# A change to a kernel

A Trainium2 kernel in Tile. Each change is traced through the code before it is run; then its result is given, and at the end why.

## The inputs

From the reference program:

~~~python
D_MODEL = 1024
BATCH = 1
SEQ = 1024
DEPTH = 1
N_ATT_HEADS = 4
ATT_DK = 64
ATT_DV = 2 * ATT_DK
ATT_QK_W = N_ATT_HEADS * 2 * ATT_DK
ATT_V_W = N_ATT_HEADS * ATT_DV
Q_BLOCK = 128
CHUNK = 128
SGU_GROUPS = 4
SGU_GROUP_DIM = 128
SGU_W = SGU_GROUPS * SGU_GROUP_DIM
IN_W = 2 * ATT_QK_W + ATT_V_W + 2 * SGU_W
BRANCH_W = ATT_V_W + SGU_W
N_EXPERTS = 16
CAP_FACTOR = 2
D_FF_EXPERT = 2048
EPS = 1e-6
kernel_name = "hybrid_diffattn_sgu_ec_moe_encoder"
_drawn_inputs = setup_inputs
def setup_inputs(seed: int = 0) -> dict:
    key = jax.random.key(seed)
    ks = jax.random.split(key, 24)
    f32 = jnp.float32
    L, D = DEPTH, D_MODEL
    nrm = lambda k, shape, scale: jax.random.normal(k, shape, f32) * scale
    return {
        "x": jax.random.normal(ks[0], (BATCH, SEQ, D), f32),
        "norm_mix_g": 1.0 + nrm(ks[1], (L, D), 0.02),
        "w_in": nrm(ks[2], (L, D, IN_W), D ** -0.5),
        "w_gate": nrm(ks[3], (L, D, 2 * D), D ** -0.5),
        "b_gate": nrm(ks[4], (L, 2 * D), 0.02),
        "lam_q1": nrm(ks[5], (L, ATT_DK), 0.1),
        "lam_k1": nrm(ks[6], (L, ATT_DK), 0.1),
        "lam_q2": nrm(ks[7], (L, ATT_DK), 0.1),
        "lam_k2": nrm(ks[8], (L, ATT_DK), 0.1),
        "subln_g": 1.0 + nrm(ks[9], (L, ATT_DV), 0.02),
        "sgu_ln_g": 1.0 + nrm(ks[10], (L, SGU_W), 0.02),
        "sgu_ln_b": nrm(ks[11], (L, SGU_W), 0.02),
        "sgu_w": nrm(ks[12], (L, SGU_GROUPS, CHUNK, CHUNK), CHUNK ** -0.5),
        "sgu_b": 1.0 + nrm(ks[13], (L, SGU_GROUPS, CHUNK), 0.02),
        "w_branch": nrm(ks[14], (L, BRANCH_W, D), (BRANCH_W // 2) ** -0.5),
        "w_out": nrm(ks[15], (L, D, D), D ** -0.5),
        "norm_ffn_g": 1.0 + nrm(ks[16], (L, D), 0.02),
        "w_router": nrm(ks[17], (L, D, N_EXPERTS), D ** -0.5),
        "w_e_gate": nrm(ks[18], (L, N_EXPERTS, D, D_FF_EXPERT), D ** -0.5),
        "w_e_up": nrm(ks[19], (L, N_EXPERTS, D, D_FF_EXPERT), D ** -0.5),
        "w_e_down": nrm(ks[20], (L, N_EXPERTS, D_FF_EXPERT, D), D_FF_EXPERT ** -0.5),
        "final_norm_g": 1.0 + nrm(ks[21], (D,), 0.02),
    }
def setup_inputs(seed=0):
    import zlib
    import numpy as np
    out = dict(_drawn_inputs(seed))
    spreads = {}
    factors = {'b_gate': 8.0,
     'lam_q1': 8.0,
     'lam_k2': 3.091,
     'subln_g': 5.011,
     'sgu_ln_g': 6.726,
     'sgu_ln_b': 7.367,
     'sgu_b': 7.644,
     'norm_ffn_g': 4.49,
     'final_norm_g': 2.749}
    for name, (base, spread) in spreads.items():
        noise = np.random.default_rng([zlib.crc32(name.encode()), seed]).standard_normal(out[name].shape)
        drawn = base * np.exp(spread * noise) if base else spread * noise
        out[name] = __import__('jax').numpy.asarray(drawn.astype(out[name].dtype))
    for name, factor in factors.items():
        out[name] = (out[name] * factor).astype(out[name].dtype)
    return out
~~~

## The kernel

This version passes the check below. Lines that stand in the diff are not repeated here, as marked.

~~~python
import math
from contextlib import ExitStack
import concourse.bass as bass
import concourse.tile as tile
from concourse import mybir
from concourse._compat import with_exitstack
F32 = mybir.dt.float32
F32R = mybir.dt.float32r
BF = mybir.dt.bfloat16
I32 = mybir.dt.int32
AF = mybir.ActivationFunctionType
OP = mybir.AluOpType
AX = mybir.AxisListType
S, D = 1024, 1024
H = 4
# ... lines 16 to 22 stand in the diff
    return ap.bitcast(F32)
@with_exitstack
def block_kernel(ctx, tc, x, wpre, wexp, cols, rows, sguw, out):
    nc = tc.nc
    ctx.enter_context(tc.manual_schedule())
# ... lines 28 to 57 stand in the diff
            state["load"] += 1
        while state["split"] <= min(i + sa, NPIECE - 1):
            split(state["split"])
            state["split"] += 1
    def take(i):
        return hi.pop(i), lo.pop(i)
    colt = cst.tile([128, 33 + 128], F32, name="colt")
    nc.gpsimd.dma_start(colt, cols)
    g_mix, b_gate, g_sub, g_ffn = colt[:, 0:8], colt[:, 8:24], colt[:, 24:25], colt[:, 25:33]
    w_r = colt[:, 33:161].rearrange("p (k e) -> p k e", k=8)
    ramp = cst.tile([128, 128], F32, name="ramp")
    nc.gpsimd.iota(ramp, pattern=[[1, 128]], base=0, channel_multiplier=-1,
                   allow_small_or_imprecise_dtypes=True)
    ident = cst.tile([128, 128], F32, name="ident")
    nc.vector.tensor_scalar(ident, ramp, 0.0, None, op0=OP.is_equal)
    tri = cst.tile([128, 128], BF, name="tri")
    nc.vector.tensor_scalar(tri, ramp, 0.0, None, op0=OP.is_ge)
    ones_b = cst.tile([128, 128], BF, name="ones_b")
    nc.vector.memset(ones_b, 1.0)
    ones_f = cst.tile([128, 128], F32, name="ones_f")
    nc.vector.memset(ones_f, 1.0)
    slots_f = cst.tile([128, 128], F32, name="slots_f")
    nc.gpsimd.iota(slots_f, pattern=[[1, 128]], base=1, channel_multiplier=0,
                   allow_small_or_imprecise_dtypes=True)
    stat = cst.tile([128, 8, 8], F32, name="stat")
    acc_d = drm.tile([S, D], F32, name="acc_d")
    h2_d = drm.tile([S, D], F32, name="h2_d")
    gate_d = drm.tile([16, 128, 1024], F32, name="gate_d")
    stk_d = drm.tile([10, 128, 1024], F32R, name="stk_d")
    def bcast_row(t, lo_, n):
        nc.gpsimd.dma_start(t, bass.AP(tensor=rows.tensor, offset=rows.offset + lo_, ap=[[0, 128], [1, n]]))
    def rstd_of(dst, ssq, n, eng=None):
        nc.vector.tensor_scalar(dst, ssq, 1.0 / n, EPS, op0=OP.mult, op1=OP.add)
        nc.vector.reciprocal(dst, dst)
        nc.scalar.activation(dst, dst, AF.Sqrt)
    xt = []
    for t in range(8):
        v = slot([128, 1024], F32, "x")
        nc.sync.dma_start(v, x[t * 128:(t + 1) * 128, :])
# ... lines 97 to 116 stand in the diff
                nc.tensor.transpose(p[:, j * 128:(j + 1) * 128], xt[4 * n + j][:, k * 128:(k + 1) * 128], ident)
            h_, l_ = hT[k][0][:, n * 512:(n + 1) * 512], hT[k][1][:, n * 512:(n + 1) * 512]
            nc.scalar.activation(h_, p, AF.Copy, scale=g_mix[:, k:k + 1])
            nc.vector.scalar_tensor_tensor(l_, p, g_mix[:, k:k + 1], f32(h_), op0=OP.mult, op1=OP.subtract)
    def gemm_t(p, w, rh, halves=(0, 1), cut=lambda w, k: w[:, k * 128:(k + 1) * 128], nk=8):
        wh, wl = w
        for ns in (halves if isinstance(halves[0], tuple) else (halves,)):
            for k in range(nk):
                rhh, rhl = rh[k]
                for a, b, first, last in ((wh, rhh, k == 0, False), (wh, rhl, False, False),
                                          (wl, rhh, False, k == nk - 1)):
                    for n in ns:
                        mm(p[:, n * 512:(n + 1) * 512], cut(a, k), b[:, n * 512:(n + 1) * 512],
                           start=first, stop=last)
    def gemm_n(p, lhs, ws):
        for k in range(8):
            lh, ll = lhs(k)
            wh, wl = ws[k // 2]
            wh, wl = wh[:, (k % 2) * 512:(k % 2 + 1) * 512], wl[:, (k % 2) * 512:(k % 2 + 1) * 512]
# ... lines 136 to 155 stand in the diff
        p = pbig("psn")
        v = slot([128, 2, 512], F32, "sn")
        for j in range(2):
            t = 2 * tp + j
            gemm_n(p[:, j * 512:(j + 1) * 512], col_tok(t), ws)
            nc.scalar.activation(v[:, j], p[:, j * 512:(j + 1) * 512], AF.Gelu, accum_out=stat[:, 2, t:t + 1])
            nc.vector.tensor_scalar(stat[:, 3, t:t + 1], stat[:, 2, t:t + 1], -1.0 / 512, None, op0=OP.mult)
            nc.vector.tensor_scalar(v[:, j], v[:, j], stat[:, 3, t:t + 1], None, op0=OP.add)
            jk = slot([128, 512], F32, "junk")
            nc.scalar.activation(jk, v[:, j], AF.Square, accum_out=stat[:, 4, t:t + 1])
        sn.append(v)
    ws = None
    rstd_of(stat[:, 5, :], stat[:, 4, :], 512)
    for t in range(8):
        v = sn[t // 2][:, t % 2]
        nc.vector.scalar_tensor_tensor(v, v, stat[:, 5, t:t + 1], lng[:, 0], op0=OP.mult, op1=OP.mult)
        nc.vector.tensor_add(v, v, lng[:, 1])
    lam = cst.tile([128, 4], F32, name="lam")
    lj = cst.tile([128, 64], F32, name="lj")
    for j in range(2):
        o = 512 + 128 * j
        nc.vector.scalar_tensor_tensor(lj, sgub[:, o:o + 64], 1.0, sgub[:, o + 64:o + 128], op0=OP.mult,
                                       op1=OP.mult, accum_out=lam[:, j:j + 1])
    def gate_block(b):
        advance(PG + b, SA, RA)
        p = pbig("pg")
        gemm_t(p, take(PG + b), hT)
        g = slot([128, 1024], F32, "gst")
        nc.scalar.activation(g, p, AF.Sigmoid, bias=b_gate[:, b:b + 1])
        nc.gpsimd.dma_start(gate_d[b], g)
    for b in range(2):
        gate_block(b)
    bT = uT
    for g in range(4):
        p = pbig("pz")
        for c in range(8):
            mm(p[:, c * 128:(c + 1) * 128], sn[c // 2][:, c % 2, g * 128:(g + 1) * 128], swt[:, g, :],
               start=True, stop=True)
        z = slot([128, 8, 128], F32, "z")
        nc.vector.tensor_tensor(z, p.rearrange("p (c t) -> p c t", c=8),
                                sgub[:, None, g * 128:(g + 1) * 128].to_broadcast([128, 8, 128]), op=OP.add)
        nc.vector.tensor_mul(uT[g], uT[g], z.rearrange("p c t -> p (c t)"))
    for b in range(2, 16):
        gate_block(b)
# ... lines 200 to 206 stand in the diff
        p = pbig("pv")
        for j in range(2):
            gemm_n(p[:, j * 512:(j + 1) * 512], col_tok(2 * tp + j), ws)
        vh, vl = slot([128, 2, 512], F32R, "vh"), slot([128, 2, 512], F32R, "vl")
        pr = p.rearrange("p (a c) -> p a c", a=2)
        nc.scalar.activation(vh, pr, AF.Copy)
        nc.vector.tensor_sub(vl, pr, f32(vh))
        vv.append((vh, vl))
    ws = None
    stk = {}
    for h in range(H):
        Q = [slot([128, 1024], F32R, f"Q{c}") for c in range(2)]
        K = [slot([128, 1024], F32R, f"K{c}") for c in range(2)]
        LQ = slot([128, 1024], F32R, "LQ")
        LK = slot([128, 1024], F32R, "LK")
        for j, (dst, lw, sc) in enumerate(((Q, LQ, 0.125), (K, LK, 1.0))):
            advance(PQK + 2 * h + j, SA, RA)
            p = pbig("pqk")
            gemm_t(p, take(PQK + 2 * h + j), hT)
            for c in range(2):
                r, o = slice(64 * c, 64 * c + 64), slice(64 - 64 * c, 128 - 64 * c)
                nc.scalar.activation(dst[c][r], p[r], AF.Copy, scale=sc)
                nc.vector.scalar_tensor_tensor(lw[r], p[r], sc, f32(dst[c][r]), op0=OP.mult, op1=OP.subtract)
                nc.gpsimd.dma_start(dst[c][o], dst[c][r] if j == 0 else lw[r])
        st = [Q[0], Q[1], K[0], K[1], LQ]
        if h >= 2:
            for j in range(5):
                nc.gpsimd.dma_start(stk_d[(h - 2) * 5 + j], st[j])
# ... lines 235 to 255 stand in the diff
            r = slice(64 * c, 64 * c + 64)
            qs = slice(qt * 128, qt * 128 + 128)
            for n in range(2):
# ... lines 259 to 321 stand in the diff
        nc.scalar.activation(bh, bT[g], AF.Copy)
        nc.vector.tensor_sub(bl, bT[g], f32(bh))
        bhl.append((bh, bl))
    bT = uT = None
# ... lines 326 to 342 stand in the diff
    def gate_in(b):
        g = slot([128, 1024], F32, "gin")
        nc.sync.dma_start(g, gate_d[b])
        return g
    mx = []
    for dt in range(8):
        if dt % 2 == 0:
            advance(PBS + dt // 2, SA, RA)
            w = take(PBS + dt // 2)
        m = gate_in(8 + dt)
        p = pbig("pys")
        gemm_t(p, w, bhl, nk=4, cut=lambda w, k, o=(dt % 2) * 512: w[:, o + k * 128:o + (k + 1) * 128])
        nc.vector.tensor_mul(m, m, p)
        mx.append(m)
        if dt % 2 == 0:
            subln(dt // 2)
    oT = bhl = None
    mT = []
    for dt in range(8):
        if dt % 2 == 0:
            advance(PBA + dt // 2, SA, RA)
            w = take(PBA + dt // 2)
        ga = gate_in(dt)
        p = pbig("pya")
        gemm_t(p, w, ahl, nk=4, cut=lambda w, k, o=(dt % 2) * 512: w[:, o + k * 128:o + (k + 1) * 128])
        nc.vector.tensor_mul(ga, ga, p)
        nc.vector.tensor_add(ga, ga, mx[dt])
        mx[dt] = None
        mh, ml = slot([128, 1024], F32R, "mh"), slot([128, 1024], F32R, "ml")
        nc.scalar.activation(mh, ga, AF.Copy)
        nc.vector.tensor_sub(ml, ga, f32(mh))
        mT.append((mh, ml))
    ahl = None
    gfb = slot([128, 1024], F32, "gfb")
    bcast_row(gfb, 1792, 1024)
    wr = cst.tile([128, 8, 16], F32, name="wr")
# ... lines 379 to 384 stand in the diff
    def sorted_list(src):
        dst = sml.tile([16, 128], F32, name="srt", bufs=2)
        cur = src
        for r in range(16):
            nc.vector.max(dst[:, 8 * r:8 * r + 8], cur)
            if r < 15:
                nx = sml.tile([16, 128], F32, name="srw", bufs=2)
                nc.vector.match_replace(nx, dst[:, 8 * r:8 * r + 8], cur, -3.0e38)
                cur = nx
        return dst
    def bitonic(m):
        d = 64
        while d:
            nx = sml.tile([16, 128], F32, name="bit", bufs=3)
            a = m.rearrange("p (b two d) -> p b two d", two=2, d=d)
            b = nx.rearrange("p (b two d) -> p b two d", two=2, d=d)
            nc.vector.tensor_tensor(b[:, :, 0], a[:, :, 0], a[:, :, 1], op=OP.max)
            nc.vector.tensor_tensor(b[:, :, 1], a[:, :, 0], a[:, :, 1], op=OP.min)
# ... lines 403 to 409 stand in the diff
        ts = slice(t * 128, t * 128 + 128)
        for k in range(8):
            (mh, ml), (wh, wl) = mT[k], wo[k]
            for a, b, f, l in ((mh, wh, k == 0, False), (mh, wl, False, False), (ml, wh, False, k == 7)):
                for n in range(2):
# ... lines 415 to 432 stand in the diff
        nc.vector.tensor_reduce(rs[:, 2:3], pl, axis=AX.X, op=OP.max)
        nc.vector.scalar_tensor_tensor(rs[:, 3:4], rs[:, 2:3], -1.0, rs[:, 1:2], op0=OP.mult, op1=OP.mult)
# ... lines 435 to 440 stand in the diff
        row = sml.tile([16, 128], F32, name="row", bufs=2)
        nc.vector.tensor_scalar(row, pt, sg, None, op0=OP.mult)
        srt = sorted_list(row)
        if t == 0:
            topv = srt
        else:
            m = sml.tile([16, 128], F32, name="bit", bufs=3)
            nc.vector.scalar_tensor_tensor(m, srt, -1.0, topv, op0=OP.mult, op1=OP.max)
            if t < 7:
# ... lines 450 to 456 stand in the diff
    nc.vector.tensor_copy(thb, pth)
    thbb = thb[:, None, :].to_broadcast([128, 8, 16])
    gt = cst.tile([128, 8, 16], BF, name="gt")
    eq = cst.tile([128, 8, 16], BF, name="eq")
    nc.vector.tensor_tensor(eq, aff, thbb, op=OP.is_equal)
    nc.vector.tensor_tensor(gt, aff, thbb, op=OP.is_gt)
    def prefix(p, m, last):
        mm(p, tri, m, start=True, stop=False)
        for t in range(1, 8):
            mm(p[:, t:, :], ones_b, m[:, t - 1:t, :].to_broadcast([128, 8 - t, 16]), start=False,
               stop=last and t == 7)
    pc = psml("pc", (128, 8, 16))
    prefix(pc, eq, False)
    for t in range(8):
        mm(pc, ones_b, gt[:, t:t + 1, :].to_broadcast([128, 8, 16]), start=False, stop=(t == 7))
    sel = cst.tile([128, 8, 16], BF, name="sel")
    nc.vector.scalar_tensor_tensor(sel, pc, float(CAP), eq, op0=OP.is_le, op1=OP.mult)
    nc.vector.tensor_add(sel, sel, gt)
    pc2 = psml("pc2", (128, 8, 16))
    prefix(pc2, sel, True)
    slotm = cst.tile([128, 8, 16], F32, name="slotm")
    nc.vector.tensor_tensor(slotm, pc2, sel, op=OP.mult)
    aux = cst.tile([128, 8, 16, 5], BF, name="aux")
    tmp = cst.tile([128, 8, 16], F32, name="auxt")
    nc.gpsimd.iota(aux[:, :, :, 0], pattern=[[1, 8], [0, 16]], base=0, channel_multiplier=0,
                   allow_small_or_imprecise_dtypes=True)
    nc.gpsimd.iota(aux[:, :, :, 1], pattern=[[0, 8], [0, 16]], base=0, channel_multiplier=1,
                   allow_small_or_imprecise_dtypes=True)
    nc.vector.tensor_copy(aux[:, :, :, 2], aff)
    nc.vector.tensor_tensor(tmp, aff, aux[:, :, :, 2], op=OP.subtract)
    nc.vector.tensor_copy(aux[:, :, :, 3], tmp)
    nc.vector.tensor_tensor(aux[:, :, :, 4], tmp, aux[:, :, :, 3], op=OP.subtract)
    IDX, GV, XS, XT, HT, GU = {}, {}, {}, {}, {}, {}
    def prep(e):
        oh = slot([128, 8, 128], BF, "oh")
        nc.vector.tensor_tensor(oh, slots_f[:, None, :].to_broadcast([128, 8, 128]),
                                slotm[:, :, e:e + 1].to_broadcast([128, 8, 128]), op=OP.is_equal)
        pa = psml("pa", (128, 8))
        for t in range(8):
            mm(pa[:, 0:5], oh[:, t, :], aux[:, t, e, :], start=(t == 0), stop=(t == 7))
        ax = sml.tile([128, 8], F32, name="ax", bufs=3)
        nc.vector.tensor_copy(ax[:, 0:5], pa[:, 0:5])
        idx = sml.tile([128, 1], I32, name="idx", bufs=3)
        nc.vector.scalar_tensor_tensor(idx, ax[:, 0:1], 128.0, ax[:, 1:2], op0=OP.mult, op1=OP.add)
        nc.vector.tensor_add(ax[:, 5:6], ax[:, 2:3], ax[:, 3:4])
        nc.vector.tensor_add(ax[:, 6:7], ax[:, 5:6], ax[:, 4:5])
        xs = slot([128, 1024], F32, "xs")
        nc.gpsimd.indirect_dma_start(out=xs, out_offset=None, in_=h2_d[:, :],
                                     in_offset=bass.IndirectOffsetOnAxis(ap=idx[:, :1], axis=0))
        IDX[e], GV[e], XS[e] = idx, ax[:, 6:7], xs
    def xst(e):
        xh, xl = slot([128, 8, 128], F32R, "xh"), slot([128, 8, 128], F32R, "xl")
        for j in range(2):
            pt = psml("pxs", (128, 4, 128))
            for k in range(4):
                nc.tensor.transpose(pt[:, k, :], XS[e][:, (4 * j + k) * 128:(4 * j + k + 1) * 128], ident)
            js = slice(4 * j, 4 * j + 4)
            nc.scalar.activation(xh[:, js], pt, AF.Copy)
            nc.vector.tensor_sub(xl[:, js], pt, f32(xh[:, js]))
# ... lines 516 to 526 stand in the diff
                for n in range(2):
                    mm(p[:, n * 512:(n + 1) * 512], a[:, k, :], b[:, n * 512:(n + 1) * 512], start=f, stop=l)
        hh = slot([128, 2, 512], F32, "hh")
        nc.scalar.activation(hh[:, 0], p[:, 0:512], AF.Silu)
# ... lines 531 to 544 stand in the diff
        base = NPRE + (e * 4 + q) * 12 + 8
        for f in range(4):
            advance(base + f, MSA, MRA)
            wh, wl = take(base + f)
            st, en = q == 0 and f == 0, q == 3 and f == 3
            for a, b, s_, l in ((0, wh, st, False), (0, wl, False, False), (1, wh, False, en)):
                for n in range(2):
                    mm(p[:, n * 512:(n + 1) * 512], ht[:, a, f, :], b[:, n * 512:(n + 1) * 512],
                       start=s_, stop=l)
        if q == 3:
            y = slot([128, 1024], F32, "y")
            nc.scalar.activation(y, p, AF.Copy, scale=GV[e])
            nc.gpsimd.indirect_dma_start(out=acc_d[:, :], out_offset=bass.IndirectOffsetOnAxis(
# ... lines 558 to 575 stand in the diff
    for t in range(8):
        ts = slice(t * 128, t * 128 + 128)
        v = slot([128, 1024], F32, "fx")
        nc.sync.dma_start(v, acc_d[ts, :])
        j = slot([128, 1024], F32, "fj")
        rs = sml.tile([128, 8], F32, name="rs", bufs=3)
        nc.scalar.activation(j, v, AF.Square, accum_out=rs[:, 0:1])
# ... lines 583 to 588 stand in the diff
    w_in, w_gate, w_br, w_out = a["w_in"][0], a["w_gate"][0], a["w_branch"][0], a["w_out"][0]
    def cols(w):
        return [b.reshape(8, 128, 128).transpose(1, 0, 2).reshape(128, 1024)
                for b in np.split(w, w.shape[1] // 128, axis=1)]
    def wide(w):
        return [w[256 * j:256 * j + 256].reshape(2, 128, 512).transpose(1, 0, 2).reshape(128, 1024)
                for j in range(4)]
    def branch(w):
        v = w.reshape(4, 128, 4, 2, 128).transpose(2, 1, 3, 0, 4)
        return [v[j].reshape(128, 1024) for j in range(4)]
    q, k, v, u, s = (w_in[:, 512 * j:512 * j + 512] for j in range(5))
    qk = [m for pair in zip(cols(q), cols(k)) for m in pair]
    pre = cols(u) + wide(s) + cols(w_gate) + wide(v) + qk + branch(w_br[512:]) + branch(w_br[:512]) \
        + [w_out[128 * j:128 * j + 128] for j in range(8)]
    wpre = np.stack(pre)
    ex = np.empty((E, 4, 12, 128, 1024), w_out.dtype)
    gate, up, down = a["w_e_gate"][0], a["w_e_up"][0], a["w_e_down"][0]
    ex[:, :, :8, :, :512] = gate.reshape(E, 8, 128, 4, 512).transpose(0, 3, 1, 2, 4)
    ex[:, :, :8, :, 512:] = up.reshape(E, 8, 128, 4, 512).transpose(0, 3, 1, 2, 4)
    ex[:, :, 8:] = down.reshape(E, 4, 4, 128, 1024)
    colv = np.concatenate([a["norm_mix_g"][0].reshape(8, 128).T, a["b_gate"][0].reshape(16, 128).T,
                           a["subln_g"][0].reshape(1, 128).T, a["norm_ffn_g"][0].reshape(8, 128).T,
                           a["w_router"][0].reshape(8, 128, 16).transpose(1, 0, 2).reshape(128, 128)], axis=1)
    rowv = np.concatenate([a["sgu_ln_g"][0], a["sgu_ln_b"][0], a["sgu_b"][0].reshape(-1),
                           a["lam_q1"][0], a["lam_k1"][0], a["lam_q2"][0], a["lam_k2"][0],
                           a["norm_ffn_g"][0], a["final_norm_g"]])
    sguw = a["sgu_w"][0].transpose(2, 0, 1)
    return [("x", a["x"][0]), ("wpre", wpre), ("wexp", ex.reshape(E * 48, 128, 1024)), ("cols", colv),
            ("rows", rowv), ("sguw", sguw)]
def kernel(**inputs):
    import numpy as _np
    import concourse.bacc as _bacc
    from concourse.bass_utils import run_bass_kernel_spmd as _run
    nc = _bacc.Bacc("TRN2", target_bir_lowering=False, num_devices=1)
    arrays, args = {}, []
    for name, a in _pack(inputs):
        a = _np.ascontiguousarray(a)
        arrays[name] = a
        args.append(nc.dram_tensor(name, a.shape, mybir.dt.from_np(a.dtype), kind="ExternalInput").ap())
    args.append(nc.dram_tensor("out_0", (S, D), F32, kind="ExternalOutput").ap())
    with tile.TileContext(nc) as tc:
        block_kernel(tc, *args)
    r = _run(nc, [arrays], core_ids=[0])
    return r.results[0]["out_0"].reshape(1, S, D)
~~~

## The check

Each version is built for the chip and then run in the instruction-level simulator with its race detector on. The run must end, and the outputs must be finite and agree with the reference within bounds. A version can fail by a data race, a semaphore race, a deadlock, NaN or inf, wrong values, a read of memory that it has not written, or a refusal by the build. The simulator fills memory that was never written with NaN and refuses most reads of bytes that still belong to an earlier tile. Tile gives a tile its slot at its first write; tiles of one tag take their slots in the order in which the code first writes them, while other ready work may be reordered; a deadlock over slots is found when the kernel is built. The race detector takes semaphore waits and drains, with what follows from them, as order. Queue order serves between TensorE's matmuls and transposes, except in the row-tile case below; on another engine it does not order a compute instruction's write after an earlier compute instruction's read, whatever the distance. It also counts as data races, when nothing orders them, two engines on one PSUM bank and 32-partition quadrant, reads included; two matmuls from different row tiles of one tiling mode into one bank and quadrant; and two Pool instructions in which different Q7 cores both read or both write the same 16 partitions, the cores being counted from each operand's start partition. A wait on an engine's compute instruction covers its earlier compute instructions. Most reads of SBUF or PSUM bytes last written under another tensor's name are refused, padding included.

## Change 1, to the kernel above

~~~diff
--- before.py
+++ after.py
@@ -16,7 +16,8 @@
 E, CAP = 16, 128
 EPS = 1e-6
 LAMBDA_INIT = 0.2
-NSLOT = 46
+NSLOT = 37
+NEXTRA = 10
 PU, PS_, PG, PV, PQK, PBS, PBA, PO = 0, 4, 8, 24, 28, 36, 40, 44
 NPRE = 52
 def f32(ap):
@@ -28,30 +29,39 @@
     cst = ctx.enter_context(tc.tile_pool(name="cst", bufs=1))
     big = ctx.enter_context(tc.tile_pool(name="big", bufs=1))
     sml = ctx.enter_context(tc.tile_pool(name="sml", bufs=2))
+    ext = ExitStack()
+    extra = {"pool": ext.enter_context(tc.tile_pool(name="ext0", bufs=1))}
     psp = ctx.enter_context(tc.tile_pool(name="psp", bufs=1, space=bass.MemoryType.PSUM))
     drm = ctx.enter_context(tc.tile_pool(name="drm", bufs=1, space=bass.MemoryType.DRAM))
     def slot(shape, dt, name):
         return big.tile(shape, dt, name=name, tag="s", bufs=NSLOT)
+    def slot2(shape, dt, name):
+        return extra["pool"].tile(shape, dt, name=name, tag="s2", bufs=NEXTRA)
     def pbig(name, shape=(128, 1024)):
         return psp.tile(list(shape), F32, name=name, tag="P", bufs=3)
     def psml(name, shape=(128, 512)):
         return psp.tile(list(shape), F32, name=name, tag="t", bufs=2)
     mm = nc.tensor.matmul
     raw, hi, lo = {}, {}, {}
-    state = {"load": 0, "split": 0}
+    state = {"load": 0, "split": 0, "live2": 0}
+    where = {0: False, 1: False}
     NPIECE = NPRE + E * 48
     def load(i):
-        t = slot([128, 1024], F32, "raw")
+        in2 = i >= NPRE and state["live2"] < NEXTRA
+        state["live2"] += in2
+        where[i] = in2
+        t = (slot2 if in2 else slot)([128, 1024], F32, "raw")
         src = wpre[i] if i < NPRE else wexp[i - NPRE]
         nc.sync.dma_start(t, src)
         raw[i] = t
     def split(i):
-        h = slot([128, 1024], F32R, "whi")
+        h = (slot2 if PO <= i < NPRE else slot)([128, 1024], F32R, "whi")
         l = slot([128, 1024], F32R, "wlo")
         r = raw.pop(i)
         nc.scalar.activation(h, r, AF.Copy)
         nc.vector.tensor_sub(l, r, f32(h))
         hi[i], lo[i] = h, l
+        state["live2"] -= where.pop(i)
     def advance(i, sa, ra):
         while state["load"] <= min(i + ra, NPIECE - 1):
             load(state["load"])
@@ -97,20 +107,17 @@
         xt.append(v)
         if t == 3:
             load(0)
-            state["load"] = 1
-    lng = slot([128, 2, 512], F32, "lng")
-    bcast_row(lng, 0, 1024)
-    sgub = slot([128, 768], F32, "sgub")
-    bcast_row(sgub, 1024, 768)
-    swt = slot([128, 4, 128], F32, "swt")
-    nc.gpsimd.dma_start(swt, sguw)
-    hT = [(slot([128, 1024], F32R, "hTh"), slot([128, 1024], F32R, "hTl")) for _ in range(8)]
-    def prep_half(n):
+            load(1)
+            state["load"] = 2
+    hT = [((slot2 if k < 5 else slot)([128, 1024], F32R, "hTh"), (slot2 if k < 5 else slot)([128, 1024], F32R, "hTl"))
+          for k in range(8)]
+    def norm_x(n):
         for t in range(4 * n, 4 * n + 4):
             j = slot([128, 1024], F32, "junk")
             nc.scalar.activation(j, xt[t], AF.Square, accum_out=stat[:, 0, t:t + 1])
             rstd_of(stat[:, 1, t:t + 1], stat[:, 0, t:t + 1], D)
             nc.vector.tensor_scalar(xt[t], xt[t], stat[:, 1, t:t + 1], None, op0=OP.mult)
+    def turn_x(n):
         for k in range(8):
             p = psml("pT") if k % 2 else pbig("pTb", (128, 512))
             for j in range(4):
@@ -136,20 +143,38 @@
             mm(p, lh, wh, start=(k == 0), stop=False)
             mm(p, lh, wl, start=False, stop=False)
             mm(p, ll, wh, start=False, stop=(k == 7))
-    SA, RA = 1, 3
-    prep_half(0)
-    prep_half(1)
+    SA, RA = 2, 5
+    norm_x(0)
+    turn_x(0)
+    advance(PU, 1, 1)
+    w0, w1 = take(PU), take(PU + 1)
+    pu0, pu1 = pbig("pu"), pbig("pu")
+    gemm_t(pu0, w0, hT, halves=(0,))
+    norm_x(1)
+    gemm_t(pu1, w1, hT, halves=(0,))
+    turn_x(1)
+    lng = slot([128, 2, 512], F32, "lng")
+    bcast_row(lng, 0, 1024)
+    sgub = slot([128, 768], F32, "sgub")
+    bcast_row(sgub, 1024, 768)
+    swt = slot([128, 4, 128], F32, "swt")
+    nc.gpsimd.dma_start(swt, sguw)
     uT = []
     for b in range(4):
-        advance(PU + b, SA, RA)
-        p = pbig("pu")
-        gemm_t(p, take(PU + b), hT, halves=((0,), (1,)) if b < 1 else (0, 1))
+        if b < 2:
+            p = (pu0, pu1)[b]
+            gemm_t(p, (w0, w1)[b], hT, halves=(1,))
+        else:
+            advance(PU + b, SA, RA)
+            p = pbig("pu")
+            gemm_t(p, take(PU + b), hT)
         u = slot([128, 1024], F32, "uT")
         nc.scalar.activation(u, p, AF.Gelu)
         uT.append(u)
+    xt = w0 = w1 = None
     def col_tok(t):
         return lambda k: (hT[k][0][:, t * 128:(t + 1) * 128], hT[k][1][:, t * 128:(t + 1) * 128])
-    advance(PS_, 3, 4)
+    advance(PS_, 4, 6)
     ws = [take(PS_ + j) for j in range(4)]
     sn = []
     for tp in range(4):
@@ -200,7 +225,7 @@
     nc.scalar.activation(lam[:, 0:2], lam[:, 0:2], AF.Exp)
     nc.vector.tensor_sub(lam[:, 2:3], lam[:, 1:2], lam[:, 0:1])
     nc.vector.tensor_scalar(lam[:, 2:3], lam[:, 2:3], -LAMBDA_INIT, None, op0=OP.add)
-    advance(PV, 3, 4)
+    advance(PV, 4, 6)
     ws = [take(PV + j) for j in range(4)]
     vv = []
     for tp in range(4):
@@ -235,21 +260,20 @@
         else:
             stk[h] = st
     hT = None
+    ext.close()
+    att = ExitStack()
+    attp = att.enter_context(tc.tile_pool(name="attp", bufs=1))
     oT = []
     steps = [(h, qt) for h in range(H) for qt in range(8)]
-    SC, PR, AA, AT, BIAS, ZZ = {}, {}, {}, {}, {}, {}
-    tabi = cst.tile([128, 1920], F32, name="tabi")
-    nc.gpsimd.iota(tabi, pattern=[[1, 1920]], base=-896, channel_multiplier=-1,
+    PR, AA, AT, ZZ = {}, {}, {}, {}
+    tabs = attp.tile([128, 1920], F32, name="tabs")
+    nc.gpsimd.iota(tabs, pattern=[[1, 1920]], base=-896, channel_multiplier=-1,
                    allow_small_or_imprecise_dtypes=True)
-    nc.scalar.activation(tabi, tabi, AF.Abs)
-    tabs = tabi
-    def st1(i):
+    nc.scalar.activation(tabs, tabs, AF.Abs)
+    ssq = cst.tile([128, 32], F32, name="ssq")
+    def scores(i):
         h, qt = steps[i]
-        if qt == 0:
-            nc.scalar.activation(tabs, tabs, AF.Copy, scale=0.25 if h else -0.25)
         Q0, Q1, K0, K1, LQ = stk[h]
-        zz = sml.tile([128, 8], F32, name="zz", bufs=4)
-        ZZ[i] = zz
         PR[i] = []
         for c, (Qc, Kc) in enumerate(((Q0, K0), (Q1, K1))):
             p = pbig("pS")
@@ -259,63 +283,107 @@
                 ns = slice(n * 512, n * 512 + 512)
                 mm(p[:, ns], Qc[:, qs], Kc[:, ns], start=True, stop=False)
                 mm(p[:, ns], LQ[r, qs], Kc[r, ns], start=False, stop=True)
-            s = slot([128, 1024], F32, "sc")
-            nc.vector.tensor_tensor_reduce(s, p, tabs[:, 896 - qt * 128:1920 - qt * 128], 1.0, -3.0e38,
-                                           op0=OP.add, op1=OP.max, accum_out=zz[:, c:c + 1])
-            nc.vector.tensor_scalar(zz[:, 2 + c:3 + c], zz[:, c:c + 1], -1.0, None, op0=OP.mult)
-            nc.scalar.activation(s, s, AF.Exp, bias=zz[:, 2 + c:3 + c], accum_out=zz[:, 4 + c:5 + c])
-            PR[i].append(s)
-    def st2(i):
-        zz = ZZ.pop(i)
-        p0, p1 = PR.pop(i)
+            PR[i].append(p)
+    def biasmax(i, c):
+        h, qt = steps[i]
+        if c == 0:
+            if qt == 0:
+                nc.scalar.activation(tabs, tabs, AF.Copy, scale=0.25 if h else -0.25)
+            ZZ[i] = sml.tile([128, 8], F32, name="zz", bufs=4)
+        zz = ZZ[i]
+        s = slot([128, 1024], F32, "sc")
+        nc.vector.tensor_tensor_reduce(s, PR[i][c], tabs[:, 896 - qt * 128:1920 - qt * 128], 1.0, -3.0e38,
+                                       op0=OP.add, op1=OP.max, accum_out=zz[:, c:c + 1])
+        nc.vector.tensor_scalar(zz[:, 2 + c:3 + c], zz[:, c:c + 1], -1.0, None, op0=OP.mult)
+        PR[i][c] = s
+    def expo(i, c):
+        zz, s = ZZ[i], PR[i][c]
+        nc.scalar.activation(s, s, AF.Exp, bias=zz[:, 2 + c:3 + c], accum_out=zz[:, 4 + c:5 + c])
+    def recips(i):
+        zz = ZZ[i]
         nc.vector.reciprocal(zz[:, 6:8], zz[:, 4:6])
         nc.vector.tensor_scalar(zz[:, 7:8], zz[:, 7:8], lam[:, 2:3], None, op0=OP.mult)
-        nc.scalar.activation(p0, p0, AF.Copy, scale=zz[:, 6:7])
-        nc.vector.scalar_tensor_tensor(p0, p1, zz[:, 7:8], p0, op0=OP.mult, op1=OP.add)
+        nc.scalar.activation(PR[i][0], PR[i][0], AF.Copy, scale=zz[:, 6:7])
+    def combine(i):
+        p0, p1 = PR.pop(i)
+        nc.vector.scalar_tensor_tensor(p0, p1, ZZ.pop(i)[:, 7:8], p0, op0=OP.mult, op1=OP.add)
         AA[i] = p0
-    def st3(i):
+    def turn(i):
+        a = AA[i]
+        p = pbig("pA", (128, 8, 128))
+        for k in range(8):
+            nc.tensor.transpose(p[:, k, :], a[:, k * 128:(k + 1) * 128], ident)
+        AA[i] = p
+    def a_hi(i):
+        qt = steps[i][1]
+        if qt % 4 == 0:
+            AT[0] = attp.tile([128, 8, 512], F32R, name="aTh", bufs=1)
+            AT[1] = attp.tile([128, 8, 512], F32R, name="aTl", bufs=1)
+        q4 = (qt % 4) * 128
+        nc.scalar.activation(AT[0][:, :, q4:q4 + 128], AA[i], AF.Copy)
+    def a_lo(i):
+        q4 = (steps[i][1] % 4) * 128
+        nc.vector.tensor_sub(AT[1][:, :, q4:q4 + 128], AA.pop(i), f32(AT[0][:, :, q4:q4 + 128]))
+    def av(i):
         h, qt = steps[i]
-        a = AA.pop(i)
-        if qt % 4 == 0:
-            AT[0] = [slot([128, 2, 512], F32R, "aTh") for _ in range(4)]
-            AT[1] = [slot([128, 2, 512], F32R, "aTl") for _ in range(4)]
-        q4 = (qt % 4) * 128
+        if qt % 4 != 3:
+            return
+        if qt == 3:
+            oT.append(slot([128, 1024], F32, "oT"))
+        p = psml("pO")
+        hs = slice(h * 128, h * 128 + 128)
+        for k in range(8):
+            vh, vl = vv[k // 2][0][:, k % 2, hs], vv[k // 2][1][:, k % 2, hs]
+            ah, al = AT[0][:, k, :], AT[1][:, k, :]
+            mm(p, vh, ah, start=(k == 0), stop=False)
+            mm(p, vl, ah, start=False, stop=False)
+            mm(p, vh, al, start=False, stop=(k == 7))
+        o = oT[h][:, (qt // 4) * 512:(qt // 4) * 512 + 512]
+        nc.scalar.activation(o, p, AF.Copy)
+        sq = slot([128, 512], F32, "sq")
+        nc.scalar.activation(sq, p, AF.Square)
+        p2 = psml("pq", (128, 4))
         for j in range(4):
-            p = psml("pA")
-            for kk in range(2):
-                k = 2 * j + kk
-                nc.tensor.transpose(p[:, kk * 128:(kk + 1) * 128], a[:, k * 128:(k + 1) * 128], ident)
-            pr = p[:, 0:256].rearrange("p (a q) -> p a q", a=2)
-            th, tl = AT[0][j][:, :, q4:q4 + 128], AT[1][j][:, :, q4:q4 + 128]
-            nc.scalar.activation(th, pr, AF.Copy)
-            nc.vector.tensor_sub(tl, pr, f32(th))
-        if qt % 4 == 3:
-            if qt == 3:
-                oT.append(slot([128, 1024], F32, "oT"))
-            p = psml("pO")
-            hs = slice(h * 128, h * 128 + 128)
-            for k in range(8):
-                vh, vl = vv[k // 2][0][:, k % 2, hs], vv[k // 2][1][:, k % 2, hs]
-                ah, al = AT[0][k // 2][:, k % 2, :], AT[1][k // 2][:, k % 2, :]
-                mm(p, vh, ah, start=(k == 0), stop=False)
-                mm(p, vh, al, start=False, stop=False)
-                mm(p, vl, ah, start=False, stop=(k == 7))
-            nc.scalar.activation(oT[h][:, (qt // 4) * 512:(qt // 4) * 512 + 512], p, AF.Copy)
-            if qt == 7:
-                stk.pop(h)
-                if h < 2:
-                    stk[h + 2] = [slot([128, 1024], F32R, f"ST{j}") for j in range(5)]
-                    for j in range(5):
-                        nc.gpsimd.dma_start(stk[h + 2][j], stk_d[h * 5 + j])
+            mm(p2[:, j:j + 1], sq[:, j * 128:(j + 1) * 128], ones_f[:, 0:1], start=True, stop=True)
+        nc.vector.tensor_copy(ssq[:, h * 8 + (qt // 4) * 4:h * 8 + (qt // 4) * 4 + 4], p2)
+        if qt == 7:
+            stk.pop(h)
+            if h < 2:
+                stk[h + 2] = [slot([128, 1024], F32R, f"ST{j}") for j in range(5)]
+                for j in range(5):
+                    nc.gpsimd.dma_start(stk[h + 2][j], stk_d[h * 5 + j])
     n = len(steps)
-    for i in range(-1, n + 1):
+    scores(0)
+    biasmax(0, 0)
+    expo(0, 0)
+    biasmax(0, 1)
+    expo(0, 1)
+    for i in range(n + 1):
+        if i > 0:
+            av_i = i - 2
+        if i < n:
+            recips(i)
         if i + 1 < n:
-            st1(i + 1)
-        if 0 <= i < n:
-            st2(i)
-        if 0 <= i - 1 < n:
-            st3(i - 1)
+            scores(i + 1)
+        if i > 0:
+            turn(i - 1)
+        if i + 1 < n:
+            biasmax(i + 1, 0)
+            expo(i + 1, 0)
+            biasmax(i + 1, 1)
+        if i > 0:
+            a_hi(i - 1)
+        if i + 1 < n:
+            expo(i + 1, 1)
+        if i < n:
+            combine(i)
+        if i > 0:
+            a_lo(i - 1)
+            av(i - 1)
     vv = None
+    att.close()
+    moe = ExitStack()
+    extra["pool"] = moe.enter_context(tc.tile_pool(name="ext1", bufs=1))
     bhl = []
     for g in range(4):
         bh, bl = slot([128, 1024], F32R, "bh"), slot([128, 1024], F32R, "bl")
@@ -326,17 +394,15 @@
     g_sub8 = cst.tile([128, 1], F32, name="g_sub8")
     nc.vector.tensor_scalar(g_sub8, g_sub, 1.0 - LAMBDA_INIT, None, op0=OP.mult)
     ahl = []
+    rstd_of(ssq, ssq, 128)
     def subln(h):
         ah, al = slot([128, 1024], F32R, "ah"), slot([128, 1024], F32R, "al")
         sq = slot([128, 1024], F32, "sq")
-        nc.scalar.activation(sq, oT[h], AF.Square)
         p = pbig("pss")
-        for n in range(2):
-            mm(p[:, n * 512:(n + 1) * 512], ones_f, sq[:, n * 512:(n + 1) * 512], start=True, stop=True)
-        nc.vector.tensor_scalar(sq, p, 1.0 / 128, EPS, op0=OP.mult, op1=OP.add)
-        nc.vector.reciprocal(sq, sq)
-        nc.scalar.activation(sq, sq, AF.Sqrt)
-        nc.vector.scalar_tensor_tensor(sq, oT[h], g_sub8, sq, op0=OP.mult, op1=OP.mult)
+        for j in range(8):
+            nc.tensor.transpose(p[:, j * 128:(j + 1) * 128], ssq[:, h * 8 + j:h * 8 + j + 1].to_broadcast([128, 128]),
+                                ident)
+        nc.vector.scalar_tensor_tensor(sq, oT[h], g_sub8, p, op0=OP.mult, op1=OP.mult)
         nc.scalar.activation(ah, sq, AF.Copy)
         nc.vector.tensor_sub(al, sq, f32(ah))
         ahl.append((ah, al))
@@ -379,6 +445,12 @@
     nc.vector.tensor_tensor(wr, w_r, g_ffn[:, :, None].to_broadcast([128, 8, 16]), op=OP.mult)
     advance(PO, 7, 8)
     wo = [take(PO + k) for k in range(8)]
+    state["live2"] = 8
+    def prefetch(n):
+        for _ in range(n):
+            load(state["load"])
+            state["load"] += 1
+    prefetch(6)
     aff = cst.tile([128, 8, 16], F32, name="aff")
     topv = None
     theta = cst.tile([16, 1], F32, name="theta")
@@ -403,7 +475,8 @@
             m = nx
             d //= 2
         return m
-    for t in range(8):
+    X2, RS = {}, {}
+    def out_mm(t):
         xr = slot([128, 1024], F32, "xr")
         nc.sync.dma_start(xr, x[t * 128:(t + 1) * 128, :])
         p = pbig("po")
@@ -415,18 +488,28 @@
                     mm(p[:, n * 512:(n + 1) * 512], a[:, ts], b[:, n * 512:(n + 1) * 512], start=f, stop=l)
         nc.vector.tensor_add(xr, xr, p)
         nc.gpsimd.dma_start(acc_d[ts, :], xr)
+        X2[t] = xr
+    def norm2(t):
+        ts = slice(t * 128, t * 128 + 128)
+        xr = X2[t]
         h2 = slot([128, 1024], F32, "h2")
         rs = sml.tile([128, 8], F32, name="rs", bufs=3)
         nc.scalar.activation(h2, xr, AF.Square, accum_out=rs[:, 0:1])
         rstd_of(rs[:, 1:2], rs[:, 0:1], D)
         nc.vector.scalar_tensor_tensor(h2, xr, rs[:, 1:2], gfb, op0=OP.mult, op1=OP.mult)
         nc.gpsimd.dma_start(h2_d[ts, :], h2)
+        RS[t] = rs
+    RT = {}
+    def route_a(t):
+        xr = X2[t]
         xT = slot([128, 8, 128], F32, "xT")
-        for j in range(2):
-            pt = psml("pxT", (128, 4, 128))
-            for k in range(4):
-                nc.tensor.transpose(pt[:, k, :], xr[:, (4 * j + k) * 128:(4 * j + k + 1) * 128], ident)
-            nc.scalar.activation(xT[:, 4 * j:4 * j + 4, :], pt, AF.Copy)
+        pt = pbig("pxT", (128, 8, 128))
+        for k in range(8):
+            nc.tensor.transpose(pt[:, k, :], xr[:, k * 128:(k + 1) * 128], ident)
+        nc.scalar.activation(xT, pt, AF.Copy)
+        RT[t] = xT
+    def route_b(t):
+        rs, xT = RS.pop(t), RT.pop(t)
         pl = psml("pl", (128, 16))
         for k in range(8):
             mm(pl, xT[:, k, :], wr[:, k, :], start=(k == 0), stop=(k == 7))
@@ -435,6 +518,9 @@
         nc.scalar.activation(aff[:, t, :], pl, AF.Exp, bias=rs[:, 3:4], scale=rs[:, 1:2], accum_out=rs[:, 4:5])
         nc.vector.reciprocal(rs[:, 5:6], rs[:, 4:5])
         nc.vector.tensor_scalar(aff[:, t, :], aff[:, t, :], rs[:, 5:6], None, op0=OP.mult)
+        RT[t] = None
+    def route_c(t):
+        nonlocal topv
         pt = psml("paT", (16, 128))
         nc.tensor.transpose(pt, aff[:, t, :], ident)
         sg = 1.0 if t == 0 else -1.0
@@ -450,7 +536,21 @@
                 topv = bitonic(m)
             else:
                 nc.vector.tensor_reduce(theta, m, axis=AX.X, op=OP.min)
+    for t in range(10):
+        if t < 8:
+            out_mm(t)
+        if 1 <= t < 9:
+            route_a(t - 1)
+            norm2(t - 1)
+            if t == 8:
+                route_b(7)
+        if 2 <= t:
+            if t < 9:
+                route_b(t - 2)
+            route_c(t - 2)
     mT = wo = None
+    state["live2"] -= 8
+    prefetch(16)
     pth = psml("pth", (128, 16))
     nc.tensor.transpose(pth, theta.to_broadcast([16, 128]), ident[:16, :16])
     thb = cst.tile([128, 16], F32, name="thb")
@@ -516,11 +616,13 @@
         XS.pop(e)
         XT[e] = (xh, xl)
     MSA, MRA = 6, 24
-    def gu(e, q):
+    def gu(e, q, mid):
         xh, xl = XT[e]
         p = pbig("pgu")
         base = NPRE + (e * 4 + q) * 12
         for k in range(8):
+            if k == 4:
+                mid()
             advance(base + k, MSA, MRA)
             wh, wl = take(base + k)
             for a, b, f, l in ((xh, wh, k == 0, False), (xh, wl, False, False), (xl, wh, False, k == 7)):
@@ -531,14 +633,17 @@
         nc.vector.tensor_mul(hh[:, 1], hh[:, 0], p[:, 512:1024])
         HT[e, q] = hh
     Y = {}
-    def down(e, q):
-        hh = HT.pop((e, q))
+    def turn_h(e, q):
+        hh = HT[e, q]
         pt = psml("pht", (128, 4, 128))
         for f in range(4):
             nc.tensor.transpose(pt[:, f, :], hh[:, 1, f * 128:(f + 1) * 128], ident)
         ht = slot([128, 2, 4, 128], F32R, "ht")
         nc.scalar.activation(ht[:, 0], pt, AF.Copy)
         nc.vector.tensor_sub(ht[:, 1], pt, f32(ht[:, 0]))
+        HT[e, q] = ht
+    def down(e, q):
+        ht = HT.pop((e, q))
         if q == 0:
             Y[e] = pbig("py")
         p = Y[e]
@@ -558,18 +663,23 @@
                 ap=IDX[e][:, :1], axis=0), in_=y, in_offset=None, compute_op=OP.add)
             Y.pop(e)
     prep(0)
+    advance(NPRE, 3, 24)
     xst(0)
     prev = None
     for e in range(E):
         for q in range(4):
-            gu(e, q)
-            if q == 0 and e + 1 < E:
-                prep(e + 1)
-            if q == 2 and e + 1 < E:
-                xst(e + 1)
+            def mid():
+                if prev:
+                    turn_h(*prev)
+                if q == 2 and e + 1 < E:
+                    xst(e + 1)
+                if q == 0 and e + 1 < E:
+                    prep(e + 1)
+            gu(e, q, mid)
             if prev:
                 down(*prev)
             prev = (e, q)
+    turn_h(*prev)
     down(*prev)
     gn = slot([128, 1024], F32, "gn")
     bcast_row(gn, 2816, 1024)
@@ -583,6 +693,7 @@
         rstd_of(rs[:, 1:2], rs[:, 0:1], D)
         nc.vector.scalar_tensor_tensor(j, v, rs[:, 1:2], gn, op0=OP.mult, op1=OP.mult)
         nc.scalar.dma_start(out[ts, :], j)
+    moe.close()
 def _pack(inputs):
     import numpy as np
     a = {k: np.asarray(v) for k, v in inputs.items()}
~~~

### Trace

1. The hunks in order.
   - NSLOT goes from 46 to 37, and NEXTRA = 10 is new.
   - Pool `ext0` with tag "s2", `slot2`, and the `live2`/`where` bookkeeping in `load`/`split` are new.
   - Loads 0 and 1 are issued early. hT 0..4 move to `slot2`, `prep_half` is split in two, and the first u blocks run by halves.
   - `advance(PS_, 4, 6)` and `advance(PV, 4, 6)` replace (3, 4).
   - `ext.close()` is followed by pool `attp` (tabs, aTh, aTl). Attention is re-pipelined, and `ssq` [128,32] comes from ones-matmuls.
   - `attp` is closed, pool `ext1` opens, and `subln` uses transposes of broadcast ssq columns.
   - Prefetches 6 and 16, the split routing loop, the `mid` callback and `turn_h` are new.

2. SBUF space. A slot is 1024 × 4 = 4096 B. Before: 46 × 4096 = 188416 B, plus tabi in cst at 7680 B, total 196096 B. After: 37 × 4096 = 151552 B, and the overlay pool takes the larger of 10 × 4096 = 40960 B and attp at 7680 + 2 × 16384 = 40448 B. Total 192512 B, plus ssq at 128 B, is 192640 B. This is 3456 B below the old total, and the sml tags did not grow. Space closes.

3. PSUM. Tag P is 3 × 4096 B = 6 banks and tag t is 2 banks, so all eight are used, as before. pxT (128,8,128) F32 is 4096 B, and pA is the same. Each 128-column transpose stays within a bank. p2 (128,4) sits in a t slot.

4. `where` starts as {0: False, 1: False}. `load(i)` sets `where[i]` for every i, and `split` pops each once. Before NPRE `in2` is False, so subtracting it leaves `live2` at 0. `split` runs once per i, so no KeyError arises.

5. Slots in the first phase. xt takes 8, raw 0 and 1 take 2, and hT 5..7 take 6 in s, with 10 in s2. `norm_x` junk takes 1. Total 17. `advance(PU,1,1)` loads nothing, since `state["load"]` is 2, and splits 0 and 1: 4 more, raws freed. lng, sgub and swt add 3. At b = 2, `advance(2, 2, 5)` loads 2..7 (6 raws) and splits 2, 3, 4 (6 slots, 3 raws freed). Python order: six raws first. Live: hT 6, three rows, uT 2, 6 raws, plus xt and w0/w1 until their last readers, which are already issued. xt is read last by `turn_x(1)`, so it frees by completion. A slot that waits on earlier work is no cycle.

6. A tile's release depends on its accessors, as the Tile notes put it, and not on the Python name. Can `xt = w0 = w1 = None` come too late? If holding a Python reference delayed release, 8 + 6 + 4 + 3 + 2 + 6 = 29 before the splits and 35 slots with them fit 37; b = 3 then loads raw 8 and splits 5, giving 37 or 38 with its u tile. The raws split at b = 2 are down three by then, so the peak is 29 + 6 − 3 + 1 + 2 − 1 = 34. Under either reading it fits.

7. S phase. `advance(PS_,4,6)` reaches load 10 and split 8. Live: hT 6, rows 3, uT 4, ws 8 slots, split 8 gives 2, raws 9 and 10. That is 25. sn adds 4, junk 1 or 2: 31. Gate blocks: `advance(8+b, 2, 5)` keeps 3 splits (6 slots) and 3 raws, with hT 6, rows 3, uT 4, sn 4, gst and z: about 29. At most 37.

8. V phase. `advance(PV,4,6)` with PV = 24 loads up to 30 and splits to 28: 5 splits 10, raws 2, hT 6, uT 4: 22, plus rows 3 and vh/vl 8: 33 at the fullest, while ws is still read. The next step is h = 0: Q, K, LQ, LK make 6. vv 8, uT 4, hT 6, sgub 1 at most, pieces: `advance(28,2,5)` loads to 33 and splits to 30, so 6 + 3 = 9. Total 34.

9. h = 1 is fuller. stk[0] 5 + current 6 + vv 8 + uT 4 + hT 6 = 29, and pieces 9 give 38. Does this block? After `take(PQK+2h+j)` weights are released once the matmuls finish. At h = 1, j = 0, `advance(30,2,5)` loads 31..35 and splits to 32. Before that, live pieces are those of 30 and 31 (4) and raws 32, 33 (2). Loads 34, 35 add 2: 8. Split 32 adds 2 and frees one: 9. But Q, K, LQ, LK get slots at their first writes, which come after the gemm. At that time 30 is consumed and pieces are 7. LK of h = 0 is freed after its DMA. Then Q0, Q1, LQ are written at j = 0: stk[0] 5 + 3 + vv 8 + uT 4 + hT 6 + 7 = 33. At j = 1, `advance(31,2,5)` loads 36 and splits 33: 7 + 1 + 2 = 10 before the raw frees, giving 36. Then 31 goes (−2), raw 33 goes (−1), and K0, K1, LK add 3: 36. The peak is 36 of 37.

10. h = 2 keeps stk[0] and stk[1]. The lines before the `else` stage h ≥ 2 to stk_d. Live: stk 10, vv 8, uT 4, hT 6 = 28, pieces 7 at start: 35. `advance(32,2,5)` loads 37: 36, then split 34 adds whi and wlo: 38 before raw 34 frees. Does this correct step 9's carried count? Recount after h = 1: splits 32 and 33 are 4 slots, raws 34, 35, 36 are 3, so 7. 28 + 7 = 35, load 37 makes 36, whi makes 37, wlo makes 38. wlo is needed before raw 34 can be released, and block 32 waits for nothing but its own split, already done.

11. Is that a deadlock? wlo of 34 waits for a slot; the gemm of 32 follows in the code but is other ready work, needing only PSUM and already split weights, so it can be scheduled while the first write of wlo waits. It frees the two slots of piece 32. The first s write after wlo is Q0, which comes later in tag order. The gemm has no s first write. PSUM tag P: pqk takes one slot, free after the copies of h = 1, which wrote into tiles already counted. So the cycle opens. At j = 1: after 32 is gone and Q0, Q1, LQ enter: 28 + split 33, 34 (4) + raws 35..37 (3) + 3 = 38, with 37 slots. Q1 would be short by one.

12. Q1's short slot: what can free one? LQ first writes after Q0, and Q1 comes for c = 1; order is Q0, LQ, Q1. Q1's write waits. Candidates: hT 6 are read by later gemms; vv, uT and stk[0], stk[1] are live to attention; pieces 33 and 34 are read by gemms; raws 35..37 wait for splits whose whi must be written after Q1. Gemm of 33 is `take(PQK+5)`, which needs no new s tile: `advance(33)` precedes it, but its new loads and split concern 38 and 35. Its matmuls write pqk, a P tile with three slots, and 33 is already split. So gemm 33 can run ahead and free 2 slots. Then Q1 fits, load 38 fits (38), and split 35 whi must follow: 28 + piece 34 (2) + raws 35..38 (4) + Q0, Q1, LQ (3) = 37. whi of 35 needs one more.

13. Can that one be freed? Gemm 34 belongs to h = 3 and is already split; it needs pqk, the third P slot. The P slots: gemm 32's p is still read by the Q1 writes, then freed once Q1 is in. Gemm 33's p waits for K0. Gemm 34 takes another P slot and frees 2: 35. whi and wlo of 35 enter, 37; raw 35 frees, 36; K0 enters, 37; LK next needs one. Q0, Q1, LQ of h = 2 release after their stk_d DMAs, but each waits only on its own tile: the Q fill DMAs are `dst[c][r]` for j = 0, and the stk_d writes of Q0, Q1, LQ read only complete tiles. If the Pool order is not pinned, those accesses are ready as other work, so three slots free.

14. If the Pool order is not pinned, the same release also serves step 12: Q0 goes out once its half-copy DMA and its stk_d DMA are done. The gpsimd queue order is the scheduler's unless `manual_schedule` pins it, and `ctx.enter_context(tc.manual_schedule())` stands at the top; what it pins is not printed. If it pins each engine's program order, step 11 still opens: gemm 32 on TensorE is not behind the vector `tensor_sub`. Step 12 likewise runs gemm 33 in TensorE order, and step 13's gemm 34 follows it. The Pool order puts K0's fill DMA before stk_d[Q0]; K0's fill needs K0's and LK's first writes. Then LK waits for a slot: after K0, live 28 + Q0, Q1, LQ, K0 + piece 35 (2) + raws 36..38 (3) = 37. LK needs one. TensorE has 35 ready: gemm 35 needs a P slot: gemm 33's p and gemm 34's p are held, the third is free, so gemm 35 runs and frees 2. LK and K1 enter, 37. The DMAs then run and free the Q set. It passes narrowly on any engine order.

15. Attention start. hT is freed. uT 4, vv 8, stk 10, pieces 36.. : splits 36, 37 (4) and raws 38..40 (3). That is 29, leaving 8 for `sc` (about 4), sq and oT (up to 4). At h = 1, end, oT 2, stk[2] replaced stk[0]. With h = 3: oT 4, stk[3] 5. Peak at i = 20: oT 3, stk[2] 5 + stk[3] 5, 29 + 3 + sc 4 + sq 1 = 37. It fits.

16. P tag in attention: order per i is pS, pS (i+1), then pA. pA waits for the oldest. pS c = 1 and c = 0 free after `biasmax`; pA frees at `a_lo`. The next trip's pS tiles reuse them. VectorE order is biasmax 0, biasmax 1, combine, a_lo, with no backward wait.

17. `rstd_of(ssq, ssq, 128)`: ssq columns 0..31 are written for h 0..3 and both halves, 4 each. `p2` column j sums sq over partitions for token j·128 of that half, on token partitions. The transpose of a broadcast column gives rstd[token] on all rows. Correct.

18. aTh is re-requested each fourth trip with bufs=1; `a_hi` of the next group waits for `av` reads, already in TensorE order. `attp` overlays `ext0`; `ext1` overlays `attp`, with releases tracked. The first s2 write in ext1 is the split `PO <= i < NPRE` whi, 44..51, 8 tiles. Are any of those splits earlier, while `extra["pool"]` is closed? Splits reach 37 before attention and 44 only from `advance(42, 2, 5)`, after ext1 opens. `live2` = 8, so two raws go to s2, four to s.

19. Loads i ≥ 52 before `state["live2"] = 8`: `advance(PO, 7, 8)` loads to 52. Load 52 has in2 true with live2 0, so live2 becomes 1, then is overwritten by 8. PBA's advances reach load 48. So s2 holds 8 whi, raw 52, then prefetch loads 53, 54 in s2: 11 tiles against 10. `live2` is 8 after the assignment, so 53 makes 9 and 54 makes 10. Raw 52 is not counted.

20. Does the eleventh block? Raw 54's first write waits for an s2 slot, released when wo's whi reads end, in `out_mm(7)`. The sync queue carries raw 54, then loads 55.. and then `xr` loads of `out_mm(0)`. In tag "s" order 55..58 do not depend on it, but the queue does: `nc.sync.dma_start(t, src)` for 54 precedes `nc.sync.dma_start(xr, x[...])` on SP. If program order per engine is pinned, xr waits behind 54, 54 waits for wo, wo waits for `out_mm(7)`, which needs pl PSUM slots whose release waits on xr. That is a cycle. Are range and min right? `advance(PO, 7, 8)`: PO = 44, 44 + 8 = 52, and the loop bound is `<=`, so load 52 is issued.

21. Is it really in s2 at that point? `in2 = i >= NPRE and state["live2"] < NEXTRA`: 52 ≥ 52 and 0 < 10, so yes. Tag order is raw 52 before the whis: loads run before splits in `advance`. Splits 44..46 may precede. Total is 9 either way, then 53 is 10 and 54 is 11. Whis of 44..51 are read to the end of the `out_mm` loop. Raw 52 is freed only by split 52, after the loop. No earlier release exists, so the cycle rests on SP order alone.

22. Is SP order fixed? `tc.manual_schedule()` is entered, and its name says the code's order is kept; the check allows that "other ready work may be reordered". If xr loads pass raw 54, out_mm runs and 54 enters later. `prefetch(16)` after the loop subtracts 8 from live2, giving 2, so eight more go to s2: 3 real held + 8 = 11 again. The eleventh waits for raw 52, freed by `advance(NPRE,3,24)`'s split, which needs only "s" slots, and ScalarE/VectorE run it.

23. Slots in "s" at the router: mT 16, wlo 8, gfb 1, raws 55..57 3, xr/h2/xT roughly 2 + 1 + 1: 32 or 33. Fine. `mid` calls: `turn_h` needs `HT[prev]`, set by the prior `gu`; the first trip has prev None. Closures run at once, so `q`, `e` are current. prep(e+1) at q = 0 precedes xst at q = 2. `GV` and `IDX` bufs=3 hold.

24. Weighing: the arithmetic miscount of raw 52 puts eleven live tiles on ten slots, with the wo tiles needed by work that stands behind the blocked load on SP. The remaining places close. The forecast is a deadlock over slots found at the build; the doubt is whether ready xr loads may pass the blocked one.

Verdict before the run: it deadlocks (chance of passing: 42 in 100).

### Result

The version deadlocked.

~~~text
DeadlockException: Deadlock detected!
Tile raw_4632 (needed by I-4633, InstDMACopy from kernel.py::55) is waiting for a slot of tag 's2' of pool 'ext1' (bufs=10); all of that tag's slots are held by raw_4604, raw_4630, whi_4452, whi_4524, whi_4606, whi_4610, whi_4614, whi_4618, whi_4622, whi_4626.
If the tiles on a line above must be live at the same time, raise bufs= for their tag or give some of them another tag.
  line 740, in kernel: with tile.TileContext(nc) as tc:
~~~

## Trying a fix

Step 19 found it: `state["live2"] = 8` erases the one counted for piece 52. That piece is raw_4604; raw_4630 is 53, and the waiting raw_4632 is 54. The eight whi tiles and two raws fill bufs=10. The reservation must add to the count.

~~~diff
--- before.py
+++ after.py
@@ -446,5 +446,5 @@
     advance(PO, 7, 8)
     wo = [take(PO + k) for k in range(8)]
-    state["live2"] = 8
+    state["live2"] += 8
     def prefetch(n):
         for _ in range(n):
~~~

The count is 9 before the prefetch, so only 53 enters s2 and 54 to 58 use tag s: sixteen mT, eight wlo, gfb and five raws make 30 of 37, leaving seven for xr, h2 and xT. Subtracting 8 then leaves 2, and eight later raws fill s2 exactly once the whi tiles are released. The remaining risk is a later slot cycle or a race in the new expert pipeline that this deadlock hid. Chance of passing: 82 in 100.

The patched version passed the check.

The run confirms the repair: with the reservation added to the count, the build found no slot cycle and every check passed, though the patched version was not run on a chip. It cures the fault and adds no order of its own. It gives up no part of the change: in `prefetch(6)`, piece 54 only moves from `s2` to `s`. The later `state["live2"] -= 8` already matches the addition, and the code shows no other place to mend.

## Why change 1 failed

A tile beyond `bufs` waits for an earlier tile of its tag to be released, so where that release depends on work behind the blocked load, a hand-kept count that chooses the pool must include every tile still held there. The rule comes from the code and the build's message. Before the change all these tiles shared tag `s` with 46 slots, and no count chose a pool. The message does not name what closes the cycle; likely it is the sync queue, where the blocked copy stands before the `xr` copies.

On a chip. The build stops while the instructions are being ordered, so no program exists and nothing reaches a chip.

The trace in hindsight. The forecast was right, by the real cause: steps 19 to 21 decided it.

False details:
- Step 9, "loads 31..35" and "Loads 34, 35 add 2": `advance(29, 2, 5)` already reached 34, so only 35 is new.
- Step 20, "needs pl PSUM slots": `out_mm` takes `po`; `pl` belongs to `route_b`.
- Step 21, "Splits 44..46 may precede": only 44 and 45 do; 46 is split in `advance(PO, 7, 8)`.
- Step 23, "raws 55..57 3": in the failing version `prefetch(6)` ends at 58, so four lie in `s`.

The doubt in steps 22 and 24, whether `xr` loads pass the blocked one, is settled as far as the build goes: nothing freed the slot. Steps 14 and 20 to 22 guessed what `manual_schedule` pins. The eleventh tile in step 22 comes from the same miscount and is absent from the patched version.

To carry over. When a change routes tiles to a small second pool by a hand-kept live count, run the count through every load bound (`<=` included) and every plain assignment to it, and compare it with the tiles really live. Then check whether a blocked load stands on its queue before the loads whose readers would free the slot.
